# A change to a kernel

A Trainium2 kernel in Tile. Each change is traced through the code before it is run; then its result is given, and at the end why.

## The inputs

From the reference program:

~~~python
D_MODEL = 1024
BATCH = 1
SEQ = 256
DEPTH = 2
CTX_LEN = 256
GRID_W = 64
N_MOD = 9
D_FF = 2816
EPS = 1e-6
A_HEADS = 4
A_HEAD_DIM = 128
A_WIDTH = A_HEADS * A_HEAD_DIM
MLSTM_CHUNK = 128
CONV_W = 3
B_GROUPS = 4
B_GROUP_DIM = 128
B_WIDTH = B_GROUPS * B_GROUP_DIM
SGU_CHUNK = 128
EVEN_IN = 4 * A_WIDTH + 4 * A_HEADS + 2 * B_WIDTH
EVEN_MIX = A_WIDTH + B_WIDTH
C_HEADS = 16
C_KV_HEADS = 4
C_GROUP = C_HEADS // C_KV_HEADS
C_HEAD_DIM = 64
WINDOW = 128
ATTN_BLOCK = 128
ODD_QKV = (C_HEADS + 2 * C_KV_HEADS) * C_HEAD_DIM
ROPE_BASE = 10000.0
N_EVEN = (DEPTH + 1) // 2
N_ODD = DEPTH // 2
kernel_name = 'hybrid_mlstm_sgu_swa_dit_block'
f32 = jnp.float32
_drawn_inputs = setup_inputs
def setup_inputs(seed: int = 0) -> dict:
    key = jax.random.key(seed)
    ks = jax.random.split(key, 20)
    D = D_MODEL
    def nrm(k, shape, scale):
        return jax.random.normal(k, shape, jnp.float32) * scale
    is_forget = jnp.array([0.0, 1.0, 0.0, 1.0], jnp.float32)[:, None]
    forget_lin = jnp.linspace(3.0, 6.0, A_HEADS, dtype=jnp.float32)[None, :]
    return {
        'x': nrm(ks[0], (BATCH, SEQ, D), 1.0),
        'c': nrm(ks[1], (BATCH, D), 1.0),
        'ctx': nrm(ks[2], (BATCH, CTX_LEN, D), 1.0),
        'c_ctx': nrm(ks[3], (D,), 1.0),
        'ada_w': nrm(ks[4], (DEPTH, D, N_MOD * D), 0.5 * D ** -0.5),
        'ada_b': nrm(ks[5], (DEPTH, N_MOD * D), 0.02),
        'ffn_w_in': nrm(ks[6], (DEPTH, 2, D, 2 * D_FF), D ** -0.5),
        'ffn_w_out': nrm(ks[7], (DEPTH, 2, D_FF, D), D_FF ** -0.5),
        'even_w_in': nrm(ks[8], (N_EVEN, D, EVEN_IN), D ** -0.5),
        'even_w_out': nrm(ks[9], (N_EVEN, EVEN_MIX, D), EVEN_MIX ** -0.5),
        'mlstm_conv': nrm(ks[10], (N_EVEN, CONV_W, 2 * A_WIDTH), CONV_W ** -0.5),
        'mlstm_gate_b': is_forget * forget_lin + nrm(ks[11], (N_EVEN, 4, A_HEADS), 0.1),
        'mlstm_norm': 1.0 + nrm(ks[12], (N_EVEN, A_HEADS, A_HEAD_DIM), 0.05),
        'sgu_norm': 1.0 + nrm(ks[13], (N_EVEN, B_WIDTH), 0.05),
        'sgu_ws': nrm(ks[14], (N_EVEN, B_GROUPS, SGU_CHUNK, SGU_CHUNK), SGU_CHUNK ** -0.5),
        'sgu_b': 1.0 + nrm(ks[15], (N_EVEN, B_GROUPS, SGU_CHUNK), 0.1),
        'odd_w_qkv': nrm(ks[16], (N_ODD, D, ODD_QKV), D ** -0.5),
        'odd_w_out': nrm(ks[17], (N_ODD, C_HEADS * C_HEAD_DIM, D), (C_HEADS * C_HEAD_DIM) ** -0.5),
        'attn_sink': nrm(ks[18], (N_ODD, C_HEADS), 0.5),
        'final_norm': 1.0 + nrm(ks[19], (D,), 0.05),
    }
def setup_inputs(seed=0):
    import zlib
    import numpy as np
    out = dict(_drawn_inputs(seed))
    spreads = {}
    factors = {'mlstm_norm': 8.0, 'sgu_norm': 7.518, 'sgu_b': 3.764, 'attn_sink': 40.877}
    for name, (base, spread) in spreads.items():
        noise = np.random.default_rng([zlib.crc32(name.encode()), seed]).standard_normal(out[name].shape)
        drawn = base * np.exp(spread * noise) if base else spread * noise
        out[name] = __import__('jax').numpy.asarray(drawn.astype(out[name].dtype))
    for name, factor in factors.items():
        out[name] = (out[name] * factor).astype(out[name].dtype)
    return out
~~~

## The kernel

This version passes the check below. Parts that the changes do not touch are left out, as marked.

~~~python
from contextlib import ExitStack
import numpy as np
import concourse.bass as bass
import concourse.tile as tile
from concourse import mybir
from concourse._compat import with_exitstack
F32 = mybir.dt.float32
F32R = mybir.dt.float32r
BF16 = mybir.dt.bfloat16
AF = mybir.ActivationFunctionType
ALU = mybir.AluOpType
AX = mybir.AxisListType
# ... lines 13 to 15 left out
EPS = 1e-6
KT = 8
# ... lines 18 to 34 left out
    def start(tag):
        units.extend(("st", tag, j) for j in range(4))
# ... lines 37 to 88 left out
ADA = make_ada()
def make_groups():
    items = []
    for n, (mode, pos, _, _, _, width) in enumerate(ADA):
        for p in range(width // 256):
            at = {"s": -10 + n, "t": pos + 3.5, "b": pos + 3.5}[mode]
            items.append((at, "a", (n, p)))
    for j in range(4):
        items.append((-9 + 2 * j + 0.5, "u", [j]))
    for i in range(4, len(UNITS), 2):
        items.append((i, "u", list(range(i, min(i + 2, len(UNITS))))))
    items.sort(key=lambda t: t[0])
    groups = []
    off = 0
    for _, k, v in items:
        cols = 2048 if k == "a" else sum(unit_cols(UNITS[i]) for i in v)
        groups.append((k, v, cols, off))
# ... lines 106 to 108 left out
NEXT = {t: INDEX["st", n, 0] + 3.5 if n else len(UNITS) for t, n in
        (("f00", "e"), ("f01", "f10"), ("f10", "o"), ("f11", None))}
LAST = [max(v) if k == "u" else ADA[v[0]][1] for k, v, _, _ in GROUPS]
C_ID, C_FOLD, C_N = 0, 128, 256
L_MF, L_MB, L_COS, L_SIN, L_SWP, L_N = 0, 128, 256, 512, 768, 896
S_C, S_AB, S_GB, S_CV, S_SB, S_SK, S_FN, S_N = 0, 16, 160, 161, 185, 189, 205, 213
M_WS, M_SG, M_MN, M_N = 0, 512, 1024, 1536
class Trunk:
    def __init__(self, ctx, tc, a):
        self.tc, self.nc, self.a, self.ctx = tc, tc.nc, a, ctx
        self.V, self.S, self.G, self.M = tc.nc.vector, tc.nc.scalar, tc.nc.gpsimd, tc.nc.tensor
        self.cp = ctx.enter_context(tc.tile_pool(name="cp", bufs=1))
        self.ring = ctx.enter_context(tc.tile_pool(name="ring", bufs=RING))
        self.tp = ctx.enter_context(tc.tile_pool(name="tp", bufs=5))
        self.pp = ctx.enter_context(tc.tile_pool(name="pp", bufs=8, space=PSUM))
        self.dma_ptr = 0
        self.left = [len(v) if k == "u" else 1 for k, v, _, _ in GROUPS]
        self.raw = {}
        self.slot = {}
        self.live = [0, 0]
# ... lines 129 to 131 left out
        for g, (k, v, _, _) in enumerate(GROUPS):
# ... lines 133 to 141 left out
        self.done_ptr = 0
        self.w = {}
        self.ada_ptr = 0
        self.folds = []
        self.posts = []
        self.ticks = 0
# ... lines 148 to 153 stand in the diff
        return self.tp.tile([128, cols], F32, tag="s", name=name, bufs=8)
    def bank(self, name="bank"):
        return self.pp.tile([128, 512], F32, tag="p", name=name)
    def pump(self):
        while self.dma_ptr < len(GROUPS):
            g = self.dma_ptr
# ... lines 160 to 169 left out
            t = pool.tile([128, 2048], F32, tag=tag, name=tag, bufs=n)
            src = self.a["w"][off:off + cols * 128].rearrange("(p c) -> p c", p=128)
            self.nc.sync.dma_start(t[:, :cols], src)
            self.raw[g] = t
            self.dma_ptr += 1
    def used(self, g):
        self.left[g] -= 1
        if not self.left[g]:
            self.raw.pop(g)
            self.live[self.slot.pop(g)] -= 1
        self.pump()
    def widen(self, tag):
        self.extra = self.xs.enter_context(self.tc.tile_pool(name="x" + tag, bufs=1))
        self.limit = NEXT[tag]
        self.pump()
    def narrow(self):
        if self.extra is None:
            return
        while self.live[1]:
# ... lines 189 to 192 left out
    def prep_lo(self):
        if self.half is None:
            return
        i, src, n, g = self.half
        self.half = None
        hi, lo = self.w[i]
        self.V.tensor_tensor(lo[:, :n], src, hi[:, :n].bitcast(F32), ALU.subtract)
        self.used(g)
    def prep(self):
# ... lines 202 to 210 left out
        src = self.raw[g][:, c:c + n]
        hi = self.ring.tile([128, 1024], F32R, tag="wh", name="wh")
        lo = self.ring.tile([128, 1024], F32R, tag="wl", name="wl")
        self.S.copy(hi[:, :n], src)
# ... lines 215 to 217 left out
        self.half = (i, src, n, g)
        return True
    def weight(self, u):
        i = INDEX[u]
        while self.prep_ptr <= i:
# ... lines 223 to 226 left out
    def done(self, u, ahead=True):
        i = INDEX[u]
        assert i == self.done_ptr, (u, i, self.done_ptr)
        self.w.pop(i)
        self.done_ptr += 1
        n = 0
        while ahead and self.prep_ptr < self.done_ptr + RING and n < 2 and self.prep():
            n += 1
    def tick(self):
        self.ticks += 1
        while self.folds and self.folds[0][0] + self.lag <= self.ticks:
# ... lines 238 to 241 left out
            if mode == "t" and pos < self.done_ptr:
                self.ada()
    def fill(self):
        if self.ada_ptr < len(ADA):
            mode, pos = ADA[self.ada_ptr][:2]
            if mode == "b" and pos == self.done_ptr:
# ... lines 248 to 258 stand in the diff
        _, _, l, j, c0, w = ADA[n]
        ps = self.bank("pada")
        for r in range(w // 256):
            g = self.where["a", n, r][0]
            while g not in self.raw:
                assert self.prep_ptr < self.done_ptr + RING and self.prep()
# ... lines 265 to 272 left out
        self.posts.append((l, j, c0, w, ps))
    def post(self):
        while self.posts and len(self.folds) < 2:
            l, j, c0, w, ps = self.posts.pop(0)
            t0 = self.tmp("ada0")
            self.S.copy(t0[:, 0:w], ps[:, 0:w])
            t1 = self.tp.tile([128, 512], F32, tag="ada1", name="ada1", bufs=2)
            self.V.transpose(t1[:, 0:w], t0[:, 0:w])
            self.folds.append((self.ticks, l, j, c0, w, t1))
    def settle(self):
        while self.posts or self.folds:
            self.post()
            self.fold()
    def fold(self, most=9):
        for _ in range(min(most, len(self.folds))):
            _, l, j, c0, w, t1 = self.folds.pop(0)
            ps = self.bank("pfold")
            self.M.matmul(ps[:, 0:w // 16], lhsT=self.C[:, C_FOLD:C_FOLD + 128],
                          rhs=t1[:, 0:w].rearrange("p (c s) -> p c s", s=32)[:, :, 0:2], start=True, stop=True)
            v = ps[:, 0:w // 16].rearrange("p (t q s) -> p q t s", q=4, s=2)
            mod = self.MOD[l, j]
            ks = slice(c0 // 128, (c0 + w) // 128)
            for q in range(4):
                r = slice(32 * q, 32 * q + 32)
                self.V.scalar_tensor_tensor(
                    mod[r, ks, :], v[r, q], 0.5 if j in (2, 8) else 1.0,
                    self.AB[r, l, j, ks].unsqueeze(2).to_broadcast([32, w // 128, 2]),
                    ALU.mult, ALU.add)
    def mm3(self, ps, wh, wl, xh, xl, start, stop):
        self.M.matmul(ps, lhsT=wh, rhs=xh, start=start, stop=False)
        self.M.matmul(ps, lhsT=wh, rhs=xl, start=False, stop=False)
        self.M.matmul(ps, lhsT=wl, rhs=xh, start=False, stop=stop)
    def unit(self, u, ps, lo, hi, kn=KT, src=None):
        wh, wl = self.weight(u)
        xh, xl = src or (self.NH, self.NL)
        for kt in range(kn):
            c = slice(128 * kt, 128 * kt + 128)
# ... lines 310 to 317 stand in the diff
            emit(*range(2 if first else KT))
            if first:
                for _ in range(2):
                    self.ada()
            self.post()
        for n, kt in enumerate(order):
            wh, wl = self.weight(("st", tag, n // 2))
            cs = [slice(512 * (n % 2) + 128 * i, 512 * (n % 2) + 128 * i + 128) for i in range(4)]
            for i, (lo, hi) in enumerate(spans):
                ps = pss[i][:, 0:hi - lo]
                if n:
                    self.mm3(ps, wh[:, cs[i]], wl[:, cs[i]], xh[:, kt, lo:hi], xl[:, kt, lo:hi], False, n == KT - 1)
                else:
                    self.M.matmul(ps, lhsT=wh[:, cs[i]], rhs=xh[:, kt, lo:hi], start=True, stop=False)
                    self.M.matmul(ps, lhsT=wl[:, cs[i]], rhs=xh[:, kt, lo:hi], start=False, stop=False)
                if mid and n:
                    mid(n, i)
            if n == 0:
                for i, (lo, hi) in enumerate(spans):
                    self.M.matmul(pss[i][:, 0:hi - lo], lhsT=wh[:, cs[i]], rhs=xl[:, kt, lo:hi], start=False, stop=False)
                    if mid:
# ... lines 339 to 347 stand in the diff
        self.SM = cp.tile([128, S_N], F32, name="SM")
        self.C = cp.tile([128, C_N], F32, name="C")
        self.H = cp.tile([128, KT, 512], F32, name="H")
        self.NH = cp.tile([128, KT, 512], F32R, name="NH")
        self.NL = cp.tile([128, KT, 512], F32R, name="NL")
# ... lines 353 to 355 left out
        self.NHF = cp.tile([128, 4], F32, name="NHF")
# ... lines 357 to 360 left out
        nc.sync.dma_start(self.SM, a["small"])
# ... lines 362 to 367 left out
        V.memset(self.NHF, -0.5)
        V.memset(self.SC, 0.0)
        S.activation(self.SC[:, :, 0:2], self.SM[:, S_C:S_C + 16].rearrange("p (k s) -> p k s", s=2), AF.Silu)
        self.AB = self.SM[:, S_AB:S_AB + 144].rearrange("p (l j t) -> p l j t", l=2, j=9)
        V.tensor_scalar(self.AB[:, :, 1::3, :], self.AB[:, :, 1::3, :], 1.0, None, ALU.add)
# ... lines 373 to 378 left out
    def masks(self):
        t = self.tmp("mk")
        self.G.dma_start(t[:, 0:256], self.a["late"][:, L_MF:L_MF + 256])
        self.G.tensor_copy(self.MKB, t[:, 0:256].rearrange("p (d s) -> p d s", d=2))
    def sumsq(self, m, c0):
        x = self.H[:, m, c0:512]
        t = self.SS if m == 0 else self.tmp("sq")
        self.S.activation(t[:, c0:512], x, AF.Square)
        self.SQ = t
    def sumsq_add(self, m, c0):
        if m > 1:
            self.V.tensor_tensor(self.SS[:, c0:512], self.SS[:, c0:512], self.SQ[:, c0:512], ALU.add)
    def rstd(self, c0):
        V, M = self.V, self.M
        t0 = c0 // 128
        self.settle()
        ms = self.small("ms")
        for src in (self.SS, self.SQ):
            if src is self.SQ:
                self.fill()
            ps = self.bank("pss")
            for t in range(t0, 4):
                M.matmul(ps[:, t:t + 1], lhsT=src[:, 128 * t:128 * t + 128], rhs=self.ONE[:, 0:1], start=True, stop=True)
# ... lines 402 to 417 left out
    def norm(self, l, js, jc, c0):
        R = self.rstd(c0)
        sh, sc = self.MOD[l, js], self.MOD[l, jc]
        V, S = self.V, self.S
        w = slice(c0, 512)
        def emit(*ks):
# ... lines 424 to 447 left out
    def ffn(self, l, i, c0, js, jc, jg):
        V, S = self.V, self.S
        gate = self.MOD[l, jg]
        emit = self.norm(l, js, jc, c0)
        self.lag = 1
        mid = None
        if (l, i) == (0, 0):
# ... lines 455 to 460 left out
            def mid(kt, x):
# ... lines 462 to 471 left out
        with self.tc.tile_pool(name=f"ffn{l}{i}", bufs=1) as fp:
# ... lines 473 to 475 left out
            ready = dict(zip(STARTS[tag][0], self.start(tag, emit, [(c0, 512)] * 4, mid=mid, first=mid is not None)))
            if mid:
                self.masks()
            def proj(u):
                if u in ready:
                    return ready[u]
                ps = self.bank()
# ... lines 483 to 487 left out
            for p, (fa, fb) in enumerate(PARTS):
                for f in range(fa, fb):
                    ug, uu = ("wi", l, i, 0, f), ("wi", l, i, 1, f)
                    pg = proj(ug)
                    sg = self.tmp("sg")
# ... lines 493 to 495 left out
                    hd = self.tmp("hd")
# ... lines 497 to 502 left out
                for m in range(8):
                    u = ("wo", l, i, p, m)
                    ps = self.bank()
                    self.unit(u, ps[:, 0:n], 0, n, kn=fb - fa, src=(HH, HL))
# ... lines 507 to 514 left out
    def even(self):
        nc, V, S, G, M = self.nc, self.V, self.S, self.G, self.M
        emit = self.norm(0, 3, 4, 0)
        self.narrow()
        self.lag = 3
        with self.tc.tile_pool(name="ev", bufs=1) as ep:
            MX = ep.tile([128, M_N], F32, name="MX")
            G.dma_start(MX, self.a["mix"])
            V1 = ep.tile([128, 4, 4, 129], F32, name="V1")
            V.memset(V1[:, :, :, 128:129], 1.0)
            U = ep.tile([128, 4, 512], F32, name="U")
            UG = ep.tile([128, 512], F32, name="UG")
            HA = ep.tile([128, 4, 512], F32, name="HA")
            NUH = ep.tile([36, 512], F32R, name="NUH")
            NUL = ep.tile([36, 512], F32R, name="NUL")
            COL = {k: ep.tile([128, 4, 36], F32, name="col" + k) for k in "AXWI"}
            DEC = ep.tile([128, 2, 4, 4], F32, name="DEC")
            CV = self.SM[:, S_CV:S_CV + 24].rearrange("p (i w) -> p i w", w=3)
            C0 = 0.25 * 128.0 ** -0.5
            qk = {}
            def rows_load(ps):
                IG, Z = self.tmp("IG"), self.tmp("Z")
                gb = self.SM[:, S_GB:S_GB + 1]
                G.memset(IG[0:36], 0.0)
                G.memset(Z[0:36], 0.0)
                for t, b in ((IG, 0), (Z, 64)):
                    S.activation(t[0:4], ps[b:b + 4], AF.Identity, bias=gb[b:b + 4])
                    src = ps[b + 32:b + 36].rearrange("p (s t) -> p s t", s=2)[:, :, ::-1]
                    S.activation(t[32:36].rearrange("p (s t) -> p s t", s=2), src, AF.Identity, bias=gb[b + 32:b + 36])
                return IG, Z
            def rows(IG, Z):
                r = slice(0, 36)
                st = {}
                def natural(dst, fn):
                    fn(dst[0:32], slice(0, 32), lambda x: x)
                    fn(dst[32:36].rearrange("p (s t) -> p s t", s=2)[:, :, ::-1], slice(32, 36),
                       lambda x: x.rearrange("p (s t) -> p s t", s=2))
                def chunked(dst, c, fn):
                    n = (c // 2) * 2 + 1 - c % 2
                    fn(dst[0:32, 128 * c:128 * c + 128], slice(0, 32), slice(128 * c, 128 * c + 128))
                    fn(dst[32:36, 128 * n:128 * n + 128][:, ::-1], slice(32, 36), slice(128 * c, 128 * c + 128))
                def scans():
                    e = self.tmp("re")
                    V.scalar_tensor_tensor(e[r], Z[r], -1.0, Z[r], ALU.mult, ALU.min)
                    S.activation(e[r], e[r], AF.Exp)
                    S.activation(e[r], e[r], AF.Ln, bias=self.ONE[r, 0:1])
                    V.scalar_tensor_tensor(Z[r], Z[r], 0.0, e[r], ALU.min, ALU.subtract)
                    b = ep.tile([128, 512], F32, tag="E", name="rb", bufs=2)
                    for c in range(4):
                        q = slice(128 * c, 128 * c + 128)
                        V.tensor_tensor_scan(b[r, q], self.ONE[r, 0:128], Z[r, q], 0.0, ALU.mult, ALU.add)
                    A = ep.tile([128, 512], F32, tag="E", name="rA", bufs=2)
                    V.tensor_tensor(A[r], IG[r], b[r], ALU.subtract)
                    u = ep.tile([128, 512], F32, tag="ktk", name="ru")
                    MP = self.small("MP")
                    DL = self.small("DL")
                    V.memset(MP[r, 0:1], 0.0)
                    for c in range(4):
                        q = slice(128 * c, 128 * c + 128)
                        last = slice(128 * c + 127, 128 * c + 128)
                        V.tensor_tensor_scan(u[r, q], self.ONE[r, 0:128], A[r, q], 0.0 if c == 0 else MP[r, c:c + 1], ALU.mult, ALU.max)
                        V.tensor_tensor(DL[r, c:c + 1], MP[r, c:c + 1], u[r, last], ALU.subtract)
                        if c < 3:
                            V.tensor_tensor(MP[r, c + 1:c + 2], b[r, last], u[r, last], ALU.add)
                    st.update(b=b, A=A, u=u, MP=MP, DL=DL)
                def forms():
                    b, A, u, MP = (st[k] for k in ("b", "A", "u", "MP"))
                    AN, XM, WA, IR = (self.tmp(k) for k in ("AN", "XM", "WA", "IR"))
                    natural(AN, lambda o, p, w: V.tensor_copy(o, w(A[p])))
                    natural(XM, lambda o, p, w: V.scalar_tensor_tensor(o, w(u[p]), -1.0, w(b[p]), ALU.mult, ALU.subtract))
                    for c in range(4):
                        last = slice(128 * c + 127, 128 * c + 128)
                        chunked(WA, c, lambda o, p, q: V.tensor_scalar(o, A[p, q], u[p, last], None, ALU.subtract))
                        chunked(IR, c, lambda o, p, q: V.tensor_scalar(o, u[p, q], -1.0, MP[p, c:c + 1], ALU.mult, ALU.add))
                    DR = self.small("DR", 32)
                    idv = self.ID[r, 0:64].rearrange("p (d x) -> p d x", d=2)[:, :, 0:4]
                    drv = DR[r].rearrange("p (d h c) -> p d h c", d=2, h=4)
                    for c in range(4):
                        V.tensor_scalar(drv[:, :, :, c], idv, st["DL"][r, c:c + 1], None, ALU.mult)
                    st.update(AN=AN, XM=XM, WA=WA, IR=IR, DR=DR)
                def columns():
                    for pair, fns in ((("AN", "XM"), ("A", "X")), (("WA", "IR"), ("W", "I"))):
                        ps = self.bank("pcol")
                        for n, k in enumerate(pair):
                            for c in range(4):
                                o = 144 * n + 36 * c
                                M.transpose(ps[:, o:o + 36], st[k][r, 128 * c:128 * c + 128], self.ID[r, 0:36])
                        if "W" in fns:
                            M.matmul(ps[:, 288:320], lhsT=self.ONE[r, 0:128], rhs=st["DR"][r, 0:32], start=True, stop=True)
                            S.activation(DEC, ps[:, 288:320].rearrange("p (d h c) -> p d h c", d=2, h=4), AF.Exp)
                        for n, k in enumerate(fns):
                            S.activation(COL[k], ps[:, 144 * n:144 * n + 144].rearrange("p (c x) -> p c x", c=4),
                                         AF.Copy if k == "A" else AF.Exp)
                    nat = self.tmp("nat")
                    u = st["u"]
                    natural(nat, lambda o, p, w: V.tensor_scalar(o, w(u[p]), -1.0, None, ALU.mult))
                    S.copy(NUH, nat[r])
# ... lines 612 to 633 stand in the diff
                        q = slice(128 * c, 128 * c + 128)
                        M.matmul(pS[:, q], lhsT=K[:, q], rhs=Q[:, q], start=True, stop=True)
                    for c in range(4):
                        q = slice(128 * c, 128 * c + 128)
                        M.transpose(pT[:, q], K[:, q], self.ID)
                    KTK = st["K"] = ep.tile([128, 512], F32, tag="ktk", name="ktk")
                    S.copy(KTK, pT)
                def weights():
                    kw = st["kw"] = ep.tile([128, 2, 3, 128], F32, tag="kw", name="kw")
                    for d in range(2):
                        r = 32 * d + h
                        OH = st["OH", d] = ep.tile([36, 128], F32R, tag="oh", name="oh", bufs=2)
                        V.tensor_scalar(OH, self.ONE[0:36], self.ID[0:36, r:r + 1], None, ALU.mult)
                        for p in range(3):
                            c = chunks[d][p]
                            V.tensor_scalar(kw[:, d, p], st["K"][:, 128 * c:128 * c + 128], COL["W"][:, c, r:r + 1], C0, ALU.mult, ALU.mult)
                def decay(d):
                    r = 32 * d + h
                    OH = st["OH", d]
                    pN = self.bank("pN")
                    M.matmul(pN, lhsT=OH, rhs=NUH, start=True, stop=False, skip_group_check=True)
                    M.matmul(pN, lhsT=OH, rhs=NUL, start=False, stop=False, skip_group_check=True)
                    M.matmul(pN, lhsT=self.IDB, rhs=self.MKB[:, d].unsqueeze(1).to_broadcast([128, 4, 128]), start=False, stop=True, skip_group_check=True)
                    pC = self.bank("pC")
                    for p in range(3):
                        M.matmul(pC[:, 129 * p:129 * p + 129], lhsT=st["kw"][:, d, p], rhs=V1[:, chunks[d][p], h], start=True, stop=True)
                    E = st["E", d] = ep.tile([128, 512], F32, tag="E", name="E", bufs=2)
                    for c in range(4):
                        q = slice(128 * c, 128 * c + 128)
                        S.activation(E[:, q], pN[:, q], AF.Exp, bias=COL["A"][:, c, r:r + 1])
                    CS = st["C", d] = ep.tile([128, 3, 129], F32, tag="CS", name="CS", bufs=2)
# ... lines 665 to 677 stand in the diff
                            c = chunk[p]
                            M.matmul(ps[:, 129 * n:129 * n + 129], lhsT=E[:, 128 * c:128 * c + 128], rhs=V1[:, c, h], start=True, stop=True)
                            if p:
                                M.matmul(pb[:, 129 * n:129 * n + 129], lhsT=Q[:, 128 * c:128 * c + 128], rhs=CS[:, p - 1], start=True, stop=True)
                        for n, p in enumerate(part):
# ... lines 683 to 742 stand in the diff
                    M.transpose(ps[:, 128 * i:128 * i + 128], src[:, 128 * i:128 * i + 128], self.ID)
                q = slice(128 * t, 128 * t + 128)
                pv = ps.rearrange("p (k t) -> p k t", k=4)
                S.copy(self.NH[:, k0:k0 + 4, q], pv)
                V.tensor_tensor(self.NL[:, k0:k0 + 4, q], pv, self.NH[:, k0:k0 + 4, q].bitcast(F32), ALU.subtract)
            def proj(u):
                ps = self.bank()
                self.unit(u, ps, 0, 512)
                return ps
            def token_major(c0, evac, order=(0, 1, 2, 3)):
                us = [("et", c0, j) for j in range(4)]
                for t in range(4):
                    ps = self.bank()
                    q = slice(128 * t, 128 * t + 128)
                    for n, j in enumerate(order):
                        wh, wl = self.weight(us[j])
                        for x in range(2):
                            k = 2 * j + x
                            c = slice(512 * x, 512 * x + 512)
# ... lines 762 to 766 left out
                        self.sub()
                    evac(t, ps)
                    if t == 3 and order[0]:
                        for u in us:
                            self.done(u)
                    self.tick()
            def nop():
# ... lines 774 to 783 stand in the diff
            head_len = {}
            self.bg.extend(head(0))
            for i in (5, 2, 6, 3, 7):
# ... lines 787 to 793 stand in the diff
                    self.bg.extend(st)
                self.done(("eqk", i))
                self.tick()
            self.bg.extend([lambda t=t: hnorm(t) for t in range(4)])
            token_major(2576, sgu_gate)
            token_major(2064, sgu_mix)
# ... lines 800 to 805 stand in the diff
                th = self.tmp("ot")
                S.activation(th, ps, AF.Tanh, scale=0.5)
                V.scalar_tensor_tensor(th, th, 1.0, MX[:, M_MN:M_MN + 512], ALU.add, ALU.mult)
                V.scalar_tensor_tensor(HA[:, t], HA[:, t], 0.5, th, ALU.mult, ALU.mult)
            token_major(1536, o_evac, (2, 3, 0, 1))
            gate = self.MOD[0, 5]
            pss = self.start("eo", None, [(0, 512)] * 4, mid=lambda n, i: to_feature(HA[:, 3], 3, 0) if n == i == 3 else None)
            for m in range(8):
                ps = pss[m] if m < 4 else proj(("eo", m))
# ... lines 815 to 821 left out
    def odd(self):
        nc, V, S, G, M = self.nc, self.V, self.S, self.G, self.M
        emit = self.norm(1, 3, 4, 0)
        self.narrow()
        self.lag = 2
        with self.tc.tile_pool(name="od", bufs=1) as op:
            TR = op.tile([128, 640], F32, name="TR")
            G.dma_start(TR, self.a["late"][:, L_COS:L_COS + 640])
            COS, SIN, SWP = TR[:, 0:256], TR[:, 256:512], TR[:, 512:640]
            KF = [op.tile([128, 512], F32, tag="P", name="KF", bufs=5) for _ in range(2)]
# ... lines 832 to 834 left out
            OH = op.tile([128, KT, 256], F32R, name="OH")
            OL = op.tile([128, KT, 256], F32R, name="OL")
            SK = self.SM[:, S_SK:S_SK + 16]
            NSK = op.tile([128, 16], F32, name="NSK")
            V.tensor_scalar(NSK, SK, -1.0, None, ALU.mult)
            Q, ST, PT, P = {}, {}, {}, {}
            def swap(raw):
                ps = self.bank("psw")
                M.matmul(ps[:, 0:256], lhsT=SWP, rhs=raw, start=True, stop=True)
                return ps
            def rope(raw, ps, out):
                t = self.tmp("rp")
                V.tensor_tensor(t[:, 0:256], raw, COS, ALU.mult)
                V.tensor_tensor(t[:, 256:512], ps[:, 0:256], SIN, ALU.mult)
                V.tensor_tensor(out, t[:, 0:256], t[:, 256:512], ALU.add)
            raws = {}
            def q_load(T, ps):
                t = raws[T] = op.tile([128, 256], F32, tag="qr", name="qr", bufs=2)
                S.copy(t, ps[:, 0:256])
            def q_rope(T):
                t = raws.pop(T)
                rope(t, swap(t), t)
                q = Q[T] = op.tile([128, 2, 256], F32R, tag="q", name="q", bufs=3)
# ... lines 858 to 864 left out
            pss = self.start("o", emit, [(0, 512), (0, 512), (256, 512), (256, 512)])
# ... lines 866 to 889 left out
            def scores(T, half, t):
                g = 2 * (T // 4) + half
                if half == t == 0:
                    ST[T] = op.tile([128, 5, 4], F32, tag="st", name="st", bufs=3)
                i = 2 * half + t
                st = ST[T]
                b = slice(64 * half, 64 * half + 64)
                ps = self.bank("psc")
                q = slice(128 * t, 128 * t + 128)
                M.matmul(ps, lhsT=Q[T][b, 0, q], rhs=KH[b, g // 2, :], start=True, stop=False, skip_group_check=True)
                M.matmul(ps, lhsT=Q[T][b, 0, q], rhs=KL[b, g // 2, :], start=False, stop=False, skip_group_check=True)
                M.matmul(ps, lhsT=Q[T][b, 1, q], rhs=KH[b, g // 2, :], start=False, stop=False, skip_group_check=True)
# ... lines 902 to 904 left out
                V.tensor_reduce(st[:, 0, i:i + 1], ps, AX.X, ALU.max)
                V.tensor_scalar(st[:, 1, i:i + 1], st[:, 0, i:i + 1], -0.125, NSK[:, hd:hd + 1], ALU.mult, ALU.min)
                p = P[T, half, t] = op.tile([128, 512], F32, tag="P", name="P", bufs=5)
                S.activation(p, ps, AF.Exp, scale=0.125, bias=st[:, 1, i:i + 1], accum_out=st[:, 2, i:i + 1])
            def transposes(T, half, t):
                if t == 0:
                    PT[T, half] = op.tile([128, 4, 256], F32, tag="PT", name="PT", bufs=4)
                p = P.pop((T, half, t))
                ps = self.bank("ppt")
# ... lines 914 to 916 left out
                if half == t == 1:
                    st = ST[T]
                    for x in range(2):
                        hd = head_of(T, x)
                        S.activation(st[:, 3, 2 * x:2 * x + 2], st[:, 1, 2 * x:2 * x + 2], AF.Exp, bias=SK[:, hd:hd + 1])
                    V.tensor_tensor(st[:, 2], st[:, 2], st[:, 3], ALU.add)
                    V.reciprocal(st[:, 4], st[:, 2])
            def values(T):
                ps = self.bank("pov")
# ... lines 926 to 930 left out
                pr = self.bank("prs")
                for t in range(2):
                    for half in range(2):
                        i = 2 * half + t
                        M.matmul(pr[64 * half:64 * half + 64, 128 * t:128 * t + 128], lhsT=ST[T][:, 4, i:i + 1].to_broadcast([128, 64]),
                                 rhs=self.ID, start=True, stop=True)
                rb = self.tmp("rb")
                S.copy(rb[:, 0:256], pr[:, 0:256])
                V.tensor_tensor(rb[:, 256:512], ps[:, 0:256], rb[:, 0:256], ALU.mult)
                S.copy(OH[:, T], rb[:, 256:512])
                V.tensor_tensor(OL[:, T], rb[:, 256:512], OH[:, T].bitcast(F32), ALU.subtract)
                PT.pop((T, 0))
                PT.pop((T, 1))
                Q.pop(T)
# ... lines 945 to 950 stand in the diff
                    qp[T] = self.bank()
                wh, wl = self.weight(("oq", T))
                for kt in (2 * i, 2 * i + 1):
                    c = slice(128 * kt, 128 * kt + 128)
                    self.mm3(qp[T][:, 0:256], wh[:, c], wl[:, c], self.NH[:, kt, 256:512], self.NL[:, kt, 256:512], kt == 0, kt == KT - 1)
                if i == 3:
# ... lines 957 to 962 stand in the diff
                    scores(*items[n])
                if i == 0 and T < 7 and T + 1 >= 2:
                    q_rope(T + 1)
                if T < 6:
                    q_piece(T + 2, i)
                if n >= LAG:
# ... lines 969 to 977 stand in the diff
                else:
                    ps = self.bank()
                    self.unit(("oo", m), ps[:, 0:256], 0, 256, src=(OH, OL))
                    self.done(("oo", m))
                self.sumsq_add(m, 256)
# ... lines 983 to 986 left out
    def final(self):
        R = self.rstd(256)
        self.narrow()
        yv = self.a["y"].rearrange("(k p) t -> p k t", p=128)
        for m in range(KT):
            t = self.tmp("y")
            self.V.scalar_tensor_tensor(t[:, 0:256], R[:, 256:512], self.SM[:, S_FN + m:S_FN + m + 1], self.H[:, m, 256:512], ALU.mult, ALU.mult)
            (self.nc.sync if m % 2 else self.nc.scalar).dma_start(yv[:, m, :], t[:, 0:256])
    def run(self, stop=None):
        self.setup()
        for name, fn in (
# ... lines 998 to 1003 left out
        ):
            fn()
            if stop == name:
                hv = self.a["dbg"].rearrange("(k p) t -> p k t", p=128)
                self.nc.sync.dma_start(hv, self.H)
# ... lines 1009 to 1015 left out
def unit_block(u, w):
# ... lines 1017 to 1019 left out
    if k == "st":
# ... lines 1021 to 1023 left out
    if k == "wi":
        _, l, i, s, f = u
        m = w["ffn_w_in"][l, i][:, s * DFF + 128 * f:s * DFF + 128 * f + 128]
        return colblk(m, 8)
    if k == "wo":
        _, l, i, p, m = u
# ... lines 1030 to 1073 left out
def pack(w):
    flat = np.empty(WFLAT, np.float32)
    for k, v, cols, off in GROUPS:
# ... lines 1077 to 1084 left out
        else:
            _, _, l, j, c0, width = ADA[v[0]]
# ... lines 1087 to 1089 left out
    small = np.zeros((128, S_N), np.float32)
# ... lines 1091 to 1120 left out
~~~

## The check

Each version is built for the chip and then run in the instruction-level simulator with its race detector on. The run must end, and the outputs must be finite and agree with the reference within bounds. A version can fail by a data race, a semaphore race, a deadlock, NaN or inf, wrong values, a read of memory that it has not written, or a refusal by the build. The simulator fills memory that was never written with NaN and refuses most reads of bytes that still belong to an earlier tile. Tile gives a tile its slot at its first write; tiles of one tag take their slots in the order in which the code first writes them, while other ready work may be reordered; a deadlock over slots is found when the kernel is built.

## Change 1, to the kernel above

~~~diff
--- before.py
+++ after.py
@@ -148,6 +148,7 @@
         self.lag = 1
         self.bg = []
         self.subs = 0
+        self.soon = []
     def tmp(self, name, dt=F32, cols=512):
         return self.tp.tile([128, cols], dt, tag="t", name=name)
     def small(self, name, cols=4):
@@ -248,11 +249,21 @@
                 self.ada()
     def sub(self):
         self.subs += 1
+        while self.soon and self.soon[0][0] <= self.subs:
+            self.soon.pop(0)[1]()
         if self.subs % 2 == 0 and self.bg:
             self.bg.pop(0)()
+    def later(self, *fns):
+        for i, fn in enumerate(fns):
+            self.soon.append((self.subs + 1 + i, fn))
+        self.soon.sort(key=lambda t: t[0])
     def drain(self, keep=0):
         while len(self.bg) > keep:
             self.bg.pop(0)()
+            self.flush()
+    def flush(self):
+        while self.soon:
+            self.soon.pop(0)[1]()
     def ada(self):
         n = self.ada_ptr
         self.ada_ptr += 1
@@ -310,8 +321,12 @@
             self.mm3(ps, wh[:, c], wl[:, c], xh[:, kt, lo:hi], xl[:, kt, lo:hi], kt == 0, kt == kn - 1)
             if kt % 2:
                 self.sub()
-    def start(self, tag, emit, spans, src=None, mid=None, first=False):
+    def start(self, *args, **kw):
         pss = [self.bank() for _ in range(4)]
+        for _ in self.steps(pss, *args, **kw):
+            self.sub()
+        return pss
+    def steps(self, pss, tag, emit, spans, src=None, mid=None, first=False):
         order = STARTS[tag][1]
         xh, xl = src or (self.NH, self.NL)
         if emit:
@@ -339,9 +354,9 @@
                         mid(n, i)
             if n % 2:
                 self.done(("st", tag, n // 2), not first or n > 4)
+            yield
         while self.prep_ptr < self.done_ptr + RING - 1 and self.prep():
             pass
-        return pss
     def setup(self):
         nc, a, V, S = self.nc, self.a, self.V, self.S
         cp = self.cp
@@ -612,22 +627,24 @@
                     V.tensor_tensor(NUL, nat[r], NUH.bitcast(F32), ALU.subtract)
                 return [scans, forms, columns]
             def conv(i, ps):
-                y = self.tmp("cy")
+                y, th = self.tmp("cy"), self.tmp("ct")
                 yv = y.rearrange("p (s t) -> p s t", s=2)
                 pv = ps.rearrange("p (s t) -> p s t", s=2)
                 S.activation(y, ps, AF.Identity, scale=CV[:, i, 1:2])
-                V.scalar_tensor_tensor(yv[:, :, 1:256], pv[:, :, 0:255], CV[:, i, 0:1], yv[:, :, 1:256], ALU.mult, ALU.add)
-                V.scalar_tensor_tensor(yv[:, :, 0:255], pv[:, :, 1:256], CV[:, i, 2:3], yv[:, :, 0:255], ALU.mult, ALU.add)
-                th = self.tmp("ct")
-                S.activation(th, y, AF.Tanh, scale=0.5)
-                t = ep.tile([128, 512], F32, tag="q" if i < 4 else "k", name="qk", bufs=3)
-                V.scalar_tensor_tensor(t, th, 1.0, y, ALU.add, ALU.mult)
-                qk[i] = t
+                def taps():
+                    V.scalar_tensor_tensor(yv[:, :, 1:256], pv[:, :, 0:255], CV[:, i, 0:1], yv[:, :, 1:256], ALU.mult, ALU.add)
+                    V.scalar_tensor_tensor(yv[:, :, 0:255], pv[:, :, 1:256], CV[:, i, 2:3], yv[:, :, 0:255], ALU.mult, ALU.add)
+                    S.activation(th, y, AF.Tanh, scale=0.5)
+                def silu():
+                    t = ep.tile([128, 512], F32, tag="q" if i < 4 else "k", name="qk", bufs=3)
+                    V.scalar_tensor_tensor(t, th, 1.0, y, ALU.add, ALU.mult)
+                    qk[i] = t
+                return taps, silu
             def head(h):
-                Q, K = qk.pop(h), qk.pop(4 + h)
                 st = {}
                 chunks = ((0, 1, 2, 3), (1, 0, 3, 2))
                 def scores():
+                    Q, K = st["qk"] = qk.pop(h), qk.pop(4 + h)
                     pS = st["S"] = self.bank("pS")
                     pT = self.bank("pT")
                     for c in range(4):
@@ -665,13 +682,15 @@
                     V.tensor_copy(CS[:, 0], pC[:, 0:129])
                     for p in (1, 2):
                         V.scalar_tensor_tensor(CS[:, p], CS[:, p - 1], DEC[:, d, h, p:p + 1], pC[:, 129 * p:129 * p + 129], ALU.mult, ALU.add)
-                    V.scalar_tensor_tensor(E, st["S"], C0, E, ALU.mult, ALU.mult)
+                    self.later(lambda: V.scalar_tensor_tensor(E, st["S"], C0, E, ALU.mult, ALU.mult))
                 def output(d):
                     r = 32 * d + h
                     chunk = chunks[d]
                     E, CS = st["E", d], st["C", d]
                     NM = ep.tile([128, 4, 129], F32, tag="NM", name="NM")
-                    for ps_, part in ((0, (0, 1)), (1, (2, 3))):
+                    Q = st["qk"][0]
+                    adds = []
+                    for part in ((0, 1), (2, 3)):
                         ps = self.bank("pO")
                         pb = self.bank("pB")
                         for n, p in enumerate(part):
@@ -683,60 +702,72 @@
                             c = chunk[p]
                             if p:
                                 S.activation(NM[:, c], pb[:, 129 * n:129 * n + 129], AF.Copy, scale=COL["I"][:, c, r:r + 1])
-                                V.tensor_tensor(NM[:, c], NM[:, c], ps[:, 129 * n:129 * n + 129], ALU.add)
+                                adds.append((c, ps[:, 129 * n:129 * n + 129]))
                             else:
                                 S.copy(NM[:, c], ps[:, 0:129])
-                    dn = self.small("dn")
-                    den = NM[:, :, 128]
-                    V.scalar_tensor_tensor(dn, den, -1.0, den, ALU.mult, ALU.max)
-                    V.tensor_tensor(dn, dn, COL["X"][:, :, r], ALU.max)
-                    V.reciprocal(dn, dn)
-                    db = dn.unsqueeze(2).to_broadcast([128, 4, 128])
-                    ha = HA[:, :, 128 * h:128 * h + 128]
-                    if d == 0:
-                        V.tensor_tensor(ha, NM[:, :, 0:128], db, ALU.mult)
-                    else:
-                        V.tensor_tensor(NM[:, :, 0:128], NM[:, :, 0:128], db, ALU.mult)
-                        V.tensor_tensor(ha, ha, NM[:, :, 0:128], ALU.add)
+                    def finish():
+                        for c, x in adds:
+                            V.tensor_tensor(NM[:, c], NM[:, c], x, ALU.add)
+                        dn = self.small("dn")
+                        den = NM[:, :, 128]
+                        V.scalar_tensor_tensor(dn, den, -1.0, den, ALU.mult, ALU.max)
+                        V.tensor_tensor(dn, dn, COL["X"][:, :, r], ALU.max)
+                        V.reciprocal(dn, dn)
+                        db = dn.unsqueeze(2).to_broadcast([128, 4, 128])
+                        ha = HA[:, :, 128 * h:128 * h + 128]
+                        if d == 0:
+                            V.tensor_tensor(ha, NM[:, :, 0:128], db, ALU.mult)
+                        else:
+                            V.tensor_tensor(NM[:, :, 0:128], NM[:, :, 0:128], db, ALU.mult)
+                            V.tensor_tensor(ha, ha, NM[:, :, 0:128], ALU.add)
+                    self.later(finish)
                 return [scores, weights, lambda: decay(0), lambda: decay(1), lambda: output(0), lambda: output(1)]
             def hnorm(t):
                 sq = self.tmp("hsq")
+                ms, r = self.small("hms"), self.small("hr")
                 S.activation(sq, HA[:, t], AF.Square)
-                ms = self.small("hms")
-                V.tensor_reduce(ms, sq.rearrange("p (h d) -> p h d", h=4), AX.X, ALU.add)
-                V.tensor_scalar(ms, ms, 1.0 / 128, EPS, ALU.mult, ALU.add)
-                r = self.small("hr")
-                G.tensor_tensor(r, ms, self.NHF, ALU.pow)
-                hv = HA[:, t].rearrange("p (h d) -> p h d", h=4)
-                V.tensor_tensor(hv, hv, r.unsqueeze(2).to_broadcast([128, 4, 128]), ALU.mult)
+                def stats():
+                    V.tensor_reduce(ms, sq.rearrange("p (h d) -> p h d", h=4), AX.X, ALU.add)
+                    V.tensor_scalar(ms, ms, 1.0 / 128, EPS, ALU.mult, ALU.add)
+                    G.tensor_tensor(r, ms, self.NHF, ALU.pow)
+                def scale():
+                    hv = HA[:, t].rearrange("p (h d) -> p h d", h=4)
+                    V.tensor_tensor(hv, hv, r.unsqueeze(2).to_broadcast([128, 4, 128]), ALU.mult)
+                self.later(stats, scale)
             def gelu(ps, out):
-                s = self.tmp("gs")
+                s, xh = self.tmp("gs"), self.tmp("gx")
                 S.activation(s, ps, AF.Square)
-                V.tensor_scalar(s, s, 0.044715, 1.0, ALU.mult, ALU.add)
-                xh = self.tmp("gx")
                 S.activation(xh, ps, AF.Copy, scale=0.5)
-                V.tensor_tensor(s, s, xh, ALU.mult)
-                S.activation(s, s, AF.Tanh, scale=2.0 * 0.7978845608028654)
-                V.scalar_tensor_tensor(out, s, 1.0, xh, ALU.add, ALU.mult)
+                def inner():
+                    V.tensor_scalar(s, s, 0.044715, 1.0, ALU.mult, ALU.add)
+                    V.tensor_tensor(s, s, xh, ALU.mult)
+                    S.activation(s, s, AF.Tanh, scale=2.0 * 0.7978845608028654)
+                return inner, lambda: V.scalar_tensor_tensor(out, s, 1.0, xh, ALU.add, ALU.mult)
             def sgu_gate(t, ps):
                 g = U[:, t]
-                gelu(ps, g)
-                sq = self.tmp("vsq")
-                ms = self.small("vms")
-                S.activation(sq, g, AF.Square, accum_out=ms[:, 0:1])
-                V.tensor_scalar(ms[:, 0:1], ms[:, 0:1], 1.0 / 512, EPS, ALU.mult, ALU.add)
-                r = self.small("vr")
-                G.tensor_tensor(r[:, 0:1], ms[:, 0:1], self.NHF[:, 0:1], ALU.pow)
-                V.scalar_tensor_tensor(g, g, r[:, 0:1], MX[:, M_SG:M_SG + 512], ALU.mult, ALU.mult)
+                inner, outer = gelu(ps, g)
+                ms, r = self.small("vms"), self.small("vr")
+                def square():
+                    outer()
+                    S.activation(self.tmp("vsq"), g, AF.Square, accum_out=ms[:, 0:1])
+                def stats():
+                    V.tensor_scalar(ms[:, 0:1], ms[:, 0:1], 1.0 / 512, EPS, ALU.mult, ALU.add)
+                    G.tensor_tensor(r[:, 0:1], ms[:, 0:1], self.NHF[:, 0:1], ALU.pow)
+                def scale():
+                    V.scalar_tensor_tensor(g, g, r[:, 0:1], MX[:, M_SG:M_SG + 512], ALU.mult, ALU.mult)
+                self.later(inner, square, stats, scale)
             def sgu_mix(t, ps):
                 pm = self.bank("psgu")
                 for i in range(4):
                     q = slice(128 * i, 128 * i + 128)
                     M.matmul(pm[:, q], lhsT=MX[:, M_WS + 128 * i:M_WS + 128 * i + 128], rhs=U[:, t, q], start=True, stop=True)
-                gelu(ps, UG)
-                for i in range(4):
-                    q = slice(128 * i, 128 * i + 128)
-                    V.scalar_tensor_tensor(U[:, t, q], pm[:, q], self.SM[:, S_SB + i:S_SB + i + 1], UG[:, q], ALU.add, ALU.mult)
+                inner, outer = gelu(ps, UG)
+                def join():
+                    outer()
+                    for i in range(4):
+                        q = slice(128 * i, 128 * i + 128)
+                        V.scalar_tensor_tensor(U[:, t, q], pm[:, q], self.SM[:, S_SB + i:S_SB + i + 1], UG[:, q], ALU.add, ALU.mult)
+                self.later(inner, join)
             def to_feature(src, t, k0):
                 ps = self.bank("ptf")
                 for i in range(4):
@@ -774,10 +805,10 @@
                 pass
             pss = self.start("e", emit, [(0, 512)] * 4)
             gates = rows_load(pss[0])
-            for i, ps in ((0, pss[1]), (4, pss[2]), (1, pss[3])):
-                conv(i, ps)
+            stages = [conv(i, pss[n]) for n, i in ((1, 0), (2, 4), (3, 1))]
+            self.later(*[st[0] for st in stages], *[st[1] for st in stages])
             scans, forms, columns = rows(*gates)
-            self.bg.extend([scans, nop, nop, forms, nop, nop, columns])
+            self.bg.extend([scans, nop, nop, forms, nop, nop, nop, columns])
             def v_evac(t, ps):
                 S.copy(V1[:, t, :, 0:128], ps.rearrange("p (h d) -> p h d", h=4))
             token_major(1024, v_evac)
@@ -787,7 +818,7 @@
                 ps = proj(("eqk", i))
                 if i == 3:
                     self.drain(head_len[1])
-                conv(i, ps)
+                self.later(*conv(i, ps))
                 if i >= 4:
                     st = head(i - 4)
                     head_len[i - 4] = len(st)
@@ -800,6 +831,7 @@
             def o_evac(t, ps):
                 if t == 0:
                     self.drain()
+                    self.flush()
                 if t:
                     to_feature(HA[:, t - 1], t - 1, 0)
                 to_feature(U[:, t], t, 4)
@@ -945,6 +977,7 @@
                 ST.pop(T)
             items = [(T, half, t) for T in range(8) for half in range(2) for t in range(2)]
             LAG = 3
+            EARLY = (27, 28, 29, 30, 32, 34)
             qp = {}
             def q_piece(T, i):
                 if i == 0:
@@ -957,6 +990,8 @@
                     q_load(T, qp.pop(T))
                     self.done(("oq", T))
                     self.tick()
+            pss = [self.bank() for _ in range(4)]
+            early = self.steps(pss, "oo", None, [(0, 256)] * 4, src=(OH, OL))
             for n in range(len(items) + LAG):
                 T, i = n // 4, n % 4
                 if n < len(items):
@@ -969,9 +1004,12 @@
                     transposes(*items[n - LAG])
                 if i == 3 and T > 0:
                     values(T - 1)
+                if n in EARLY:
+                    next(early)
             values(7)
+            for _ in early:
+                pass
             gate = self.MOD[1, 5]
-            pss = self.start("oo", None, [(0, 256)] * 4, src=(OH, OL))
             for m in range(8):
                 if m < 4:
                     ps = pss[m]
~~~

### Trace

1. Hunks in order.
- `__init__`: adds the list `soon`.
- `sub`, `later`, `drain`, `flush`: `sub` runs due `soon` closures before popping `bg` on even counts; `drain` flushes after each popped closure.
- `start` / `steps`: the body becomes a generator, with `sub()` after each of the 8 yields; the four banks are passed in.
- `conv`: split into an immediate activation into `y`, then `taps` (first write of `th`) and `silu` (writes `t`, tag "q"/"k"). `y` and `th` have tag "t" in `tp`.
- `head`: `qk.pop` moves into `scores`; in `decay` the E times S product goes to `later`; in `output` the adds and the division go to `finish`.
- `hnorm`, `gelu`, `sgu_gate`, `sgu_mix`: the Vector parts become deferred closures holding "t" and "s" tiles.
- The call after `start("e")`: three convs are started together, and all their taps and silus queued; one more `nop` in `bg`.
- The `eqk` loop: `self.later(*conv(i, ps))`. `o_evac`: adds `flush`.
- `odd`: `EARLY`, four banks of tag "p", generator steps run inside the score loop and finished after `values(7)`.

2. `sub` and `later`. With `subs = s`, `later(f0..f5)` queues s+1 to s+6. The sort is by due number only and is stable, so equal due numbers keep insertion order. At each `sub` the due closures run before `self.bg.pop(0)()`. A closure that calls `later` during `sub` gets s+1 at the least, so the inner loop ends. The mechanism itself is sound.

3. `start` as generator. The body of a generator runs up to each `yield`; `start` iterates it to the end, so the prep loop after the last yield still runs. During the "e" start, are there `bg` entries? None of the printed lines adds any before `even`, and `soon` is empty as well. These extra subs only move the counter by 8.

4. Slots of tag "t" around the call after `start("e")`. The pool is `tile_pool(name="tp", bufs=5)`, and `tmp` passes no `bufs`, so tag "t" has five slots. First writes in code order:
- `rows_load`: `G.memset(IG[0:36], 0.0)` takes one, `G.memset(Z[0:36], 0.0)` takes the second. Both are last read in `scans`: `V.tensor_tensor(A[r], IG[r], b[r], ALU.subtract)` and the `Z` scan.
- `stages = [conv(i, pss[n]) for n, i in ((1, 0), (2, 4), (3, 1))]`: each call runs `S.activation(y, ps, AF.Identity, ...)`, so y0, y4 and y1 take three more. Each is last read in its own `silu`: `V.scalar_tensor_tensor(t, th, 1.0, y, ...)`.

That is IG, Z, y0, y4, y1: five live tiles in five slots. The `th` tiles are named in `conv` but not yet written, so they hold nothing.

5. Who comes sixth? `later` receives `taps0, taps4, taps1, silu0, silu4, silu1`, due at s+1 to s+6. `bg` receives `scans` first. The first `sub` in `token_major(1024, v_evac)` runs taps0, whose third line `S.activation(th, y, AF.Tanh, scale=0.5)` first writes th0. If that same `sub` is even, `scans` is popped after taps0, so th0 still precedes `e = self.tmp("re")`. th0 is therefore the sixth "t" tile.

6. Can any of the five be released before th0 is written?
- y0 is released after silu0, which reads th0. Blocked on th0 itself.
- y4 and y1 are released after silu4 and silu1, which read th4 and th1. Those are first written after th0, in tag order. Blocked.
- Z and IG are released after `scans`. Its first instruction is `V.scalar_tensor_tensor(e[r], Z[r], -1.0, Z[r], ...)`, the first write of `e`, also tag "t" and later than th0. Z's update needs `e`; `b` needs Z; A, the last reader of IG, needs `b`. Blocked.

So th0 waits for a slot that only follows from th0. No reordering of other ready work helps, because tiles of one tag are first written in code order.

7. Does the unseen part of `token_major` (lines 762 to 766) matter? If those lines somehow ran `scans` first, `e` would be the sixth tile. Its release set is the same: Z and IG need `e`, and the three y tiles need their `th`, which follow. The cycle stands in either order. A further "t" tile from those lines would also need a sixth slot. Nor can a tile of another tag supply the slot: `small` uses tag "s", `ada1` has its own tag, and the `ep` tiles are in another pool.

8. Why was the old order different? The old `conv` wrote y, th and t at once, so each pair was released before the next conv needed more: IG, Z, y, th made four live tiles, with `e` a further one after release. The new order raises the demand at that point to IG, Z, three y and at least one th. The count of six against five comes from the change.

9. PSUM at the same place. `pss[1]` to `pss[3]` stay live until their taps, and `pss[0]` is released after `rows_load`. Tag "p" has 8 slots, and `token_major` takes one per tile, so banks are not the tight resource here.

10. The head chain. `decay(0)` is popped at an even count k; its product is due at k+1, `decay(1)` at k+2, `output(0)` at k+4. So E is multiplied in code before its matmuls read it. `finish` is due one sub after `output(d)`, before the next `output` rewrites NM, a one-buffer tile. `drain` flushes after each closure, keeping that order. This closes.

11. `qk.pop` in `scores`. For i = 5 onward, `silu` is due at s+2 and `head(i - 4)` is appended behind what remains in `bg`. A pop at s+1 could come first if s were odd and `bg` empty; the parity depends on left-out lines, so it is not decided here. It comes after the point of step 6 in any case.

12. `odd`. At n = 27, `values(5)` is traced before `next(early)`. Six steps run by n = 34, after `values(6)` at n = 31; the last two run after `values(7)`. Whether each step's kt is already written in OH depends on `STARTS["oo"][1]`, which is left out. Banks: four held plus scores, ppt, pov and prs come to eight, each of the latter released by its own reader. No cycle follows from the printed lines.

13. Weighing. The slot cycle of steps 4 to 6 is certain on every schedule and is met while the kernel is built, before any simulated value exists. The items in steps 11 and 12 are only possible and lie later. The forecast is a deadlock over the slots of tag "t", with th0 waiting on IG, Z, y0, y4 and y1.

Verdict before the run: it deadlocks (chance of passing: 4 in 100).

### Result

The version deadlocked.

~~~text
DeadlockException: Deadlock detected!
Tile raw_3201 (needed by I-3202, InstDMACopy from kernel.py::173) is waiting for a slot of tag 'raw' (without tag= or offset=, a tile's tag is its name) of pool 'ring' (bufs=4); all of that tag's slots are held by raw_2761, raw_2794, raw_2938, raw_2996.
Tile ct_3007 (needed by I-3024, InstActivation from kernel.py::637) is waiting for a slot of tag 't' of pool 'tp' (bufs=5); all of that tag's slots are held by IG_2998, Z_2999, cy_3006, cy_3009, cy_3012.
If the tiles on a line above must be live at the same time, raise bufs= for their tag or give some of them another tag.
  line 1155, in kernel: with tile.TileContext(nc) as tc:
~~~

## Trying a fix

Steps 4 to 6 found it: `ct_3007` is th0, and `IG_2998`, `Z_2999`, `cy_3006`, `cy_3009`, `cy_3012` fill its five slots. The `raw` line is likely the stalled weight stream behind it. `HA`, unwritten until the first `finish`, can house `IG` and `Z`.

~~~diff
--- before.py
+++ after.py
@@ -549,5 +549,5 @@
             qk = {}
             def rows_load(ps):
-                IG, Z = self.tmp("IG"), self.tmp("Z")
+                IG, Z = HA[:, 0], HA[:, 1]
                 gb = self.SM[:, S_GB:S_GB + 1]
                 G.memset(IG[0:36], 0.0)
~~~

Three y tiles plus th0 and one of th4 or `e` now fit in five slots; any later first write can wait for silu0, which needs no further "t" tile. No space is added. `scans` reads `IG` and `Z` before head 0 overwrites `HA`, and that order is tracked. The remaining risk is a hidden fault: an `OH` slice read too early through the left-out `STARTS["oo"]` order, or bank pressure. It weighs moderately. Chance of passing: 80 in 100.

The patched version deadlocked.

~~~text
DeadlockException: Deadlock detected!
Tile raw_3199 (needed by I-3200, InstDMACopy from kernel.py::173) is waiting for a slot of tag 'raw' (without tag= or offset=, a tile's tag is its name) of pool 'ring' (bufs=4); all of that tag's slots are held by raw_2761, raw_2794, raw_2938, raw_2996.
Tile re_3032 (needed by I-3033, InstTensorScalarPtr from kernel.py::573) is waiting for a slot of tag 't' of pool 'tp' (bufs=5); all of that tag's slots are held by ct_3005, ct_3008, cy_3004, cy_3007, cy_3010.
If the tiles on a line above must be live at the same time, raise bufs= for their tag or give some of them another tag.
  line 1155, in kernel: with tile.TileContext(nc) as tc:
~~~

### A second try, on top of the first

The first fault is gone: `IG` and `Z` no longer hold slots, and th0 was written. The first forecast fell short in assuming that a later first write could wait for silu0. Now `re_3032`, the `e` of `scans`, waits, while `cy_3004`, `cy_3007`, `cy_3010` and `ct_3005`, `ct_3008` fill tag "t". The line `self.later(*[st[0] for st in stages], *[st[1] for st in stages])` queues all taps before any silu. Subs one and two run taps0 and taps4, and `scans` is popped on the second: three y plus two th is five, and `e` is the sixth. The silus that free them stand behind `scans` in the code, and the run shows they did not go first. A repair must put each silu directly behind its own taps, so releases precede new demands; no further space is needed.

~~~diff
--- before.py
+++ after.py
@@ -807,5 +807,5 @@
             gates = rows_load(pss[0])
             stages = [conv(i, pss[n]) for n, i in ((1, 0), (2, 4), (3, 1))]
-            self.later(*[st[0] for st in stages], *[st[1] for st in stages])
+            self.later(*[fn for st in stages for fn in st])
             scans, forms, columns = rows(*gates)
             self.bg.extend([scans, nop, nop, forms, nop, nop, nop, columns])
~~~

In code order the peak is y0, y4, y1, th0 and at most `e`: five, on either parity, and silu0 frees two before th4. All silus end at s+6, before `forms` takes four slots. `pss[3]` stays live until s+5, two subs longer, which the eight banks should bear. Hidden faults in the left-out `oo` order or later closures remain the main risk, moderate after one wrong forecast. Chance of passing: 77 in 100.

The patched version passed the check.

The pass confirms that the slots suffice with each `silu` directly behind its own `taps` and that moving `IG` and `Z` to `HA` is safe in the check; the patched version was not run on a chip. The patch cures the fault. It gives up only the grouping of all three `taps` ahead of the silus. The reordering was never run alone; by step 4, `IG`, `Z` and the three y tiles would still fill the slots. The second try's "must" is too strong: the message also offers more `bufs` or another tag. That the `raw` line is likely a consequence is a guess.

## Why change 1 failed

The rule comes from the message and the check's statement: a tile takes its slot at its first write, tiles of one tag in code order; for the holders here, a slot comes back only after the last reader of its holder. At the first fault every holder's last reader needed a tile of the same tag written later, so the wait was a circle.

The second fault is narrower. The readers that would free four of the five slots, silu0 and silu4, need no further "t" tile (only silu1 needs one, th1), but they stood behind `scans` in the code, and the run shows that the build did not bring them forward. So under `tc.manual_schedule()`, as in this kernel, the safe count is one that closes in code order: ready work behind a waiting first write on the same engine is not to be relied on for the slot.

The old `conv` met both rules, because it wrote and read `y` and `th` within one call.

On a chip. The build stops while the instructions are being ordered, so no program exists and nothing reaches a chip.

On a chip. The build stops while the instructions are being ordered, so no program exists and nothing reaches a chip.

The trace in hindsight. Steps 4 to 6 decided the first deadlock. The trace did not foresee the second: the same queue order, all `taps` before any `silu`, overfills tag "t" even with `IG` and `Z` elsewhere.

Step 10 is too broad in "`drain` flushes after each closure, keeping that order": `drain` runs `self.bg.pop(0)()` before `self.flush()`, so a closure pending on entry is traced after the next popped one. By the printed lines no harm follows at the two calls shown. Every four calls of `sub` make two pops, so at `i == 3` the last closure popped is the `weights` of head 1, which defers nothing, and `bg` is empty before `o_evac` drains it.

Step 11's doubt needs an empty `bg`, yet by the printed lines each `eqk` unit makes two pops and at least four entries still stand before the new head, so the parity does not matter. Step 12's doubt rested on left-out lines; the patched version leaves the early `oo` steps as the change wrote them and passes, so they hold in the check. The trace did not foresee the stalled `raw` tile.

To carry over. When a change starts several stages at once and defers their readers, list the tiles of each tag in order of first write, count those still unreleased at every new first write against `bufs`, and check whether each release needs a later tile of the same tag or stands later in the code than the write that waits.
